# A change to a kernel

A Trainium2 kernel in Tile. Each change is traced through the code before it is run; then its result is given, and at the end why.

## The inputs

From the reference program:

~~~python
D_MODEL = 2048
BATCH = 1
SEQ = 512
DEPTH = 1
CHUNK = 64
D_MIX = D_MODEL
D_CONV = D_MIX // 2
CONV_GROUPS = 8
CONV_WIDTH = 3
D_GLA_V = D_MIX - D_CONV
GLA_HEADS = 4
GLA_DV = D_GLA_V // GLA_HEADS
GLA_DK = GLA_DV // 2
D_GLA_K = GLA_HEADS * GLA_DK
GATE_RANK = 16
GATE_NORMALIZER = 16.0
D_FF = 4 * D_MODEL
EPS = 1e-6
IN_SIZES = (D_CONV, D_CONV, D_CONV, D_GLA_K, D_GLA_K, D_GLA_V, D_GLA_V, GATE_RANK)
D_IN = sum(IN_SIZES)
kernel_name = "hymba_conv_gla_sqrelu_block"
_drawn_inputs = setup_inputs
def setup_inputs(seed: int = 0) -> dict:
    key = jax.random.key(seed)
    ks = jax.random.split(key, 14)
    f32 = jnp.float32
    nrm = lambda k, shape, s: jax.random.normal(k, shape, f32) * s
    gain = lambda k, shape: 1.0 + 0.02 * jax.random.normal(k, shape, f32)
    return {
        "x": jax.random.normal(ks[0], (BATCH, SEQ, D_MODEL), f32),
        "norm1_g": gain(ks[1], (DEPTH, D_MODEL)),
        "w_in": nrm(ks[2], (DEPTH, D_MODEL, D_IN), D_MODEL ** -0.5),
        "w_gate_up": nrm(ks[3], (DEPTH, GATE_RANK, D_GLA_K), GATE_RANK ** -0.5),
        "b_gate": nrm(ks[4], (DEPTH, D_GLA_K), 0.1),
        "conv_w": nrm(ks[5], (DEPTH, D_CONV, CONV_WIDTH), CONV_WIDTH ** -0.5),
        "conv_norm_g": gain(ks[6], (DEPTH, D_CONV)),
        "gla_norm_g": gain(ks[7], (DEPTH, GLA_DV)),
        "w_out": nrm(ks[8], (DEPTH, D_MIX, D_MODEL), D_MIX ** -0.5),
        "norm2_g": gain(ks[9], (DEPTH, D_MODEL)),
        "w_ff1": nrm(ks[10], (DEPTH, D_MODEL, D_FF), D_MODEL ** -0.5),
        "w_ff2": nrm(ks[11], (DEPTH, D_FF, D_MODEL), D_FF ** -0.5),
        "norm_f_g": gain(ks[12], (D_MODEL,)),
    }
def setup_inputs(seed=0):
    import zlib
    import numpy as np
    out = dict(_drawn_inputs(seed))
    spreads = {}
    factors = {'b_gate': 3.608,
     'conv_norm_g': 4.672,
     'gla_norm_g': 7.89,
     'norm2_g': 3.511,
     'norm_f_g': 2.913}
    for name, (base, spread) in spreads.items():
        noise = np.random.default_rng([zlib.crc32(name.encode()), seed]).standard_normal(out[name].shape)
        drawn = base * np.exp(spread * noise) if base else spread * noise
        out[name] = __import__('jax').numpy.asarray(drawn.astype(out[name].dtype))
    for name, factor in factors.items():
        out[name] = (out[name] * factor).astype(out[name].dtype)
    return out
~~~

## The kernel

This version passes the check below. Parts that the changes do not touch are left out, as marked.

~~~python
from contextlib import ExitStack
import concourse.bass as bass
import concourse.tile as tile
from concourse import mybir
from concourse.masks import make_identity
from concourse._compat import with_exitstack
F32 = mybir.dt.float32
F32R = mybir.dt.float32r
AF = mybir.ActivationFunctionType
ALU = mybir.AluOpType
PSUM = bass.MemoryType.PSUM
P = 128
SEQ = 512
D = 2048
NT = SEQ // P
KT = D // P
D_CONV = 1024
NG = 8
HEADS = 4
DK = 128
DV = 256
CHUNK = 64
NCHUNK = SEQ // CHUNK
RANK = 16
D_FF = 4 * D
EPS = 1e-6
UNIT = 1056
HALF = SEQ // 2
NPAIR = D_FF // (2 * P)
FORMS = (1, 5, 7, 3, 6, 2, 4)
RAWS = 4
ORDERS = ((1, 3, 2, 5, 7, 6, 4), (1, 6, 5, 3, 7, 2, 4))
NCB = 6
Q0, K0, V0, O0, A0 = 3072, 3584, 4096, 5120, 6144
@with_exitstack
def hymba_kernel(
    ctx, tc, x, x_t, w_low, w_v, w_pairs, w_feat, w_gate, conv_w, conv_g, g1, g2, gla_g, gf,
    w_out, w_out_tail, w_ff1, w_ff2, w_ff2_short, w_ff2_last, out,
):
    nc = tc.nc
    V, S, T, G = nc.vector, nc.scalar, nc.tensor, nc.gpsimd
    const = ctx.enter_context(tc.tile_pool(name="const", bufs=1))
    act = ctx.enter_context(tc.tile_pool(name="act", bufs=1))
    wp = ctx.enter_context(tc.tile_pool(name="wp", bufs=2))
    front = ctx.enter_context(ExitStack())
    ps = front.enter_context(tc.tile_pool(name="ps", bufs=1, space=PSUM))
    def bank(name, tag="mm"):
        return ps.tile([P, 512], F32, name=name, tag=tag, bufs={"mm": 4, "aux": 2, "one": 2}[tag])
    def const_tile(name, shape, dt=F32):
        return const.tile(shape, dt, name=name, tag=name)
    def unit(src, n, name, pieces=1, before=None):
        raw = wp.tile([P, UNIT], F32, name=f"raw_{name}", tag="raw", bufs=RAWS)
        hi = wp.tile([P, UNIT], F32R, name=f"hi_{name}", tag="hi", bufs=3)
        lo = wp.tile([P, UNIT], F32R, name=f"lo_{name}", tag="lo", bufs=3)
        m = n // pieces
        for p in range(pieces):
            c = slice(p * m, (p + 1) * m)
            if before:
                before(p)
            nc.sync.dma_start(raw[:, c], src[:, c])
            S.copy(hi[:, c], raw[:, c])
            V.tensor_tensor(out=lo[:, c], in0=raw[:, c], in1=hi[:, c].bitcast(F32), op=ALU.subtract)
        return hi, lo
    def mm3(dst, l, r, start, stop):
        T.matmul(dst, l[0], r[0], start=start, stop=False)
        T.matmul(dst, l[0], r[1], start=False, stop=False)
        T.matmul(dst, l[1], r[0], start=False, stop=stop)
    def slot(name, i, shape):
        return act.tile(shape, F32R, name=name, tag=f"s{i}")
    pair_tiles = {}
    def parts(name, kt):
        if kt % 2 == 0 or (name, kt // 2) not in pair_tiles:
            pair_tiles[name, kt // 2] = [
                slot(f"{name}{p}_{kt // 2}", kt // 2 + 8 * n, [P, 2, SEQ]) for n, p in enumerate("hl")
            ]
        return [t[:, kt % 2, :] for t in pair_tiles[name, kt // 2]]
    def split_scaled(src, g, name, kt):
        hi, lo = parts(name, kt)
        S.activation(hi, src, AF.Copy, scale=g)
        V.scalar_tensor_tensor(out=lo, in0=src, scalar=g, in1=hi.bitcast(F32), op0=ALU.mult, op1=ALU.subtract)
        return hi, lo
    def split(src, name, kt, into=None):
        hi, lo = into or parts(name, kt)
        S.copy(hi, src)
        V.tensor_tensor(out=lo, in0=src, in1=hi.bitcast(F32), op=ALU.subtract)
        return hi, lo
    def rsqrt_of(dst, a, pool, name):
        t = pool.tile(list(a.shape), F32, name=f"t_{name}", tag=f"rs_t{a.shape[1]}", bufs=1)
        if a.shape[1] == SEQ:
            S.activation(dst, a, AF.Abs_reciprocal_sqrt)
            for _ in range(2):
                S.activation(t, dst, AF.Square)
                V.scalar_tensor_tensor(out=t, in0=t, scalar=0.5, in1=a, op0=ALU.mult, op1=ALU.mult)
                V.scalar_tensor_tensor(out=dst, in0=t, scalar=1.5, in1=dst, op0=ALU.subtract, op1=ALU.mult)
            return
        S.activation(dst, a, AF.Sqrt)
        V.reciprocal(dst, dst)
        V.scalar_tensor_tensor(out=t, in0=dst, scalar=-0.5, in1=dst, op0=ALU.mult, op1=ALU.mult)
        V.tensor_tensor(out=t, in0=t, in1=a, op=ALU.mult)
        V.scalar_tensor_tensor(out=dst, in0=t, scalar=1.5, in1=dst, op0=ALU.add, op1=ALU.mult)
    def sum_parts(dst, w, hl):
        T.matmul(dst, w, hl[0], start=True, stop=False)
        T.matmul(dst, w, hl[1], start=False, stop=True)
    def mean_eps(a, ss, n):
        V.tensor_scalar(out=a, in0=ss, scalar1=1.0 / n, scalar2=EPS, op0=ALU.mult, op1=ALU.add)
    g1t = const_tile("g1t", [P, KT])
    nc.gpsimd.dma_start(g1t, g1)
    warm = const_tile("warm", [P, 1])
    V.memset(warm, 1.0)
    S.activation(warm, warm, AF.Copy, scale=warm)
    ident = const_tile("ident", [P, P])
    make_identity(nc, ident)
    g2t = const_tile("g2t", [P, KT])
    cgt = const_tile("cgt", [P, NG])
    cwt = const_tile("cwt", [P, 3 * NG])
    for t, s in ((g2t, g2), (cgt, conv_g), (cwt, conv_w)):
# ... lines 117 to 124 left out
    onesr = const_tile("onesr", [P, P], F32R)
# ... lines 126 to 130 left out
        base=0, channel_multiplier=1,
# ... lines 132 to 138 left out
    V.memset(block[CHUNK:, 1:2], 1.0 / 16.0)
    def feature_major(wsrc, src, name, hook=None):
        b = bank(f"fm_{name}")
        for kt in range(KT):
            if kt % 8 == 0:
                h, l = unit(wsrc[:, kt * P : (kt + 8) * P], 1024, f"{name}_{kt}")
            c = slice(kt % 8 * P, (kt % 8 + 1) * P)
            mm3(b, (h[:, c], l[:, c]), src[kt], kt == 0, kt == KT - 1)
            if hook:
                hook(kt)
        return b
    def token_major(src, wsrc, w0, nunit, ncol, ktu, name, put, hook=None, before=None, ready=()):
        bs = [bank(f"tm_{name}{i}") for i in range(NT)]
        last = nunit * ktu - 1
# ... lines 153 to 168 left out
    def load_quarters(src, i0, n, name):
        raws = []
        for q in range(4):
            raw = wp.tile([P, UNIT], F32, name=f"raw_{name}{q}", tag="raw", bufs=RAWS)
            nc.sync.dma_start(raw[:, :n], src[i0 + q])
            raws.append(raw[:, :n])
        return raws
    def split_w(src, n, name):
        hi = wp.tile([P, UNIT], F32R, name=f"hi_{name}", tag="hi", bufs=3)
        lo = wp.tile([P, UNIT], F32R, name=f"lo_{name}", tag="lo", bufs=3)
        S.copy(hi[:, :n], src)
        V.tensor_tensor(out=lo[:, :n], in0=src, in1=hi[:, :n].bitcast(F32), op=ALU.subtract)
        return hi, lo
    def plus(in0, in1, n, name, into=None):
        w = into
        if w is None:
            w = sums[-1].tile([P, 1024], F32, name=f"w_{name}", tag="w", bufs=2)[:, :n]
        V.tensor_tensor(out=w, in0=in0, in1=in1, op=ALU.add)
        return w
# ... lines 188 to 190 left out
        def parts_of(f):
            if f in (5, 6) and 1 not in w:
                w[1] = plus(b11, b12, n, f"{name}5")
                w["early"] = f == 6
            if f == 6:
                w[3] = plus(w[1], b21, n, f"{name}6", None if w["early"] else w[1])
            if f == 4:
                w[4] = plus(w[3], b22, n, f"{name}4", w[3])
            if f == 7:
                w[7] = plus(b11, b21, n, f"{name}7")
            v = {1: b12, 3: b21, 2: b22, 5: w.get(1), 6: w.get(3), 4: w.get(4), 7: w.get(7)}[f]
            return split_w(v, n, f"{name}{f}")
        return parts_of
    keep = front.enter_context(ExitStack())
    kp = keep.enter_context(tc.tile_pool(name="kp", bufs=1))
    kk = kp.tile([P, NT, 512], F32, name="kk", tag="kk")
    alow = kp.tile([P, NT, RANK], F32, name="alow", tag="alow")
    ss1 = kp.tile([P, NT, 2], F32, name="ss1", tag="ss1")
    a1 = kp.tile([P, NT], F32, name="a1", tag="a1")
    r1sq = kp.tile([P, NT], F32, name="r1sq", tag="r1sq")
    def along_free(dst, col, factor, name, pool):
        b = bank(f"{name}_ps", "one")
        d = None
        for i in range(NT + 1):
            if i:
                T.matmul(b[:, (i - 1) * P : i * P], onesg, d, start=True, stop=True)
            if i < NT:
                d = pool.tile([P, P], F32, name=f"{name}_d{i}", tag="diag", bufs=1)
                V.tensor_scalar_mul(d, ident, col[:, i : i + 1])
                yield
        S.activation(dst, b, AF.Copy, scale=factor)
    v_keep = [tc.dram_tile([P, NT, DV], F32, name=f"v_keep{h}") for h in range(HEADS)]
    og_keep = [tc.dram_tile([P, 2, SEQ], F32, name=f"og_keep{h}") for h in range(HEADS)]
    q_keep = [tc.dram_tile([P, 2, SEQ], F32, name=f"q_keep{h}") for h in range(HEADS // 2)]
    cb_keep = [tc.dram_tile([P, 2, SEQ], F32, name=f"cb_keep{h}") for h in range(NCB // 2)]
    u = []
    w_ready = []
    yt = [None] * KT
    banks_taken = [0]
    def next_bank(name):
        tag = ("mm", "mm", "mm", "mm", "aux", "aux", "one", "one")[banks_taken[0] % 8]
        banks_taken[0] += 1
        return bank(name, tag)
    with tc.tile_pool(name="mb", bufs=1) as mb:
        sums.append(mb)
        uforms = [{} for _ in range(KT // 2)]
        xp = [None] * (KT // 2)
        def x_pair(p):
            tag = ("b4", "b4", "w")[p % 3]
            xp[p] = mb.tile([P, 2, SEQ], F32, name=f"xt_{p}", tag=tag, bufs={"b4": 4, "w": 2}[tag])
            return xp[p]
        def load_u(p):
            part = x_pair(p)
            nc.sync.dma_start(part, x_t[:, 2 * p : 2 * p + 2, :])
            for m in range(2):
                S.activation(part[:, m, :], part[:, m, :], AF.Copy, scale=g1t[:, 2 * p + m : 2 * p + m + 1])
                u.append(parts("u", 2 * p + m))
            hi, lo = pair_tiles["u", p]
            S.copy(hi, part)
            V.tensor_tensor(out=lo, in0=part, in1=hi.bitcast(F32), op=ALU.subtract)
        def load_first(kt):
            part = (xp[kt // 2] if kt % 2 else x_pair(kt // 2))[:, kt % 2, :]
            nc.sync.dma_start(part, x_t[:, kt, :])
            S.activation(part, part, AF.Copy, scale=g1t[:, kt : kt + 1])
            u.append(split(part, "u", kt))
        def u_forms(p):
            b = xp[p].rearrange("p a (b c) -> p (a b) c", b=2)
            t75, t63 = (
                mb.tile([P, 2, HALF], F32, name=f"uf{n}_{p}", tag=("q", "t", "x", "v")[p % 2 * 2 + n]) for n in range(2)
# ... lines 260 to 265 left out
            hi, lo = (mb.tile([P, 4, HALF], F32R, name=f"U{q}{p}", tag=f"U{q}{p}") for q in "hl")
# ... lines 267 to 303 left out
        def norm1():
            for i in range(NT):
                for c in range(2):
                    xi = mb.tile([P, D // 2], F32, name=f"x_{i}{c}", tag="b4", bufs=4)
                    nc.gpsimd.dma_start(xi, x[i * P : (i + 1) * P, c * (D // 2) : (c + 1) * (D // 2)])
                    S.activation(xi, xi, AF.Square, accum_out=ss1[:, i, c : c + 1])
                    yield
            V.tensor_reduce(out=a1, in_=ss1, op=ALU.add, axis=mybir.AxisListType.X)
            mean_eps(a1, a1, D)
            rsqrt_of(r1, a1, mb, "r1")
            V.tensor_tensor(out=r1sq, in0=r1, in1=r1, op=ALU.mult)
            yield from along_free(r1b, r1, float(P), "r1b", mb)
        steps1 = norm1()
        def project_v(n):
            dst = {f: next_bank(f"v_{n}{f}") for f in ORDERS[1]}
            had = {}
            def value(f, name, in1, kind):
                t = mb.tile([P, 2, HALF], F32, name=f"{name}_{n}", tag=name)
                V.tensor_tensor(out=t, in0=dst[f].rearrange("p (a b) -> p a b", a=2), in1=in1, op=kind)
                had[name] = t
            def block(f, q, in1, kind):
                t = mb.tile([P, 2, HALF], F32, name=f"c{q}_{n}", tag="b4", bufs=4)
                V.tensor_tensor(out=t, in0=dst[f].rearrange("p (a b) -> p a b", a=2), in1=in1, op=kind)
                nc.gpsimd.dma_start(v_keep[2 * n + q % 2][:, q // 2 * 2 : q // 2 * 2 + 2, :], t)
            for grp in range(2):
                forms = block_forms(w_v, 4 * (2 * n + grp), 1024, f"v{n}{grp}")
                for f in ORDERS[grp]:
# ... lines 331 to 345 left out
                    if f == 1:
                        had["q"] = mb.tile([P, 2, HALF], F32, name=f"q_{n}", tag="q")
# ... lines 348 to 363 left out
        for _ in steps1:
            pass
        def feature_pair(g, name):
            forms = block_forms(w_pairs, 4 * g, 1024, name)
            def product(f, dst, start):
                hi, lo = forms(f)
                for p in range(KT // 2):
                    c = slice(p * P, (p + 1) * P)
                    sh, sl = uforms[p][f]
                    for m, (l, r) in enumerate(((hi, sh), (hi, sl), (lo, sh))):
                        T.matmul(
                            dst[:, :HALF], l[:, c], r, start=start and p == m == 0,
                            stop=p == KT // 2 - 1 and m == 2, skip_group_check=True,
                        )
            def half(tag):
                return mb.tile([P, HALF], F32, name=f"{tag}_{name}", tag=tag)
            ba, bc, bd, bb, be = (next_bank(f"{k}_{name}") for k in "acdbe")
            y = mb.tile([P, 2, SEQ], F32, name=f"y_{name}", tag="b4", bufs=4)
            product(1, ba, True)
            q1 = half("q")
            S.copy(q1, ba[:, :HALF])
            product(5, bc, True)
            q5 = half("x")
            S.copy(q5, bc[:, :HALF])
            product(7, bd, True)
            product(3, bc, False)
            product(6, bb, True)
            u_ = half("t")
            V.tensor_tensor(out=u_, in0=bb[:, :HALF], in1=q1, op=ALU.subtract)
            v_ = half("v")
            V.tensor_tensor(out=v_, in0=bd[:, :HALF], in1=u_, op=ALU.add)
            V.tensor_tensor(out=y[:, 0, :HALF], in0=bc[:, :HALF], in1=u_, op=ALU.add)
            V.tensor_tensor(out=y[:, 0, HALF:], in0=q5, in1=v_, op=ALU.add)
            product(2, ba, False)
            product(4, be, True)
            S.copy(y[:, 1, :HALF], ba[:, :HALF])
            V.tensor_tensor(out=y[:, 1, HALF:], in0=be[:, :HALF], in1=v_, op=ALU.subtract)
            return y
        for g in range(HEADS):
            y = feature_pair(g, f"og{g}")
            V.tensor_tensor(
                out=y, in0=y, in1=r1b.rearrange("p (a b) -> p a b", a=1).to_broadcast([P, 2, SEQ]), op=ALU.mult
            )
            S.activation(y, y, AF.Silu)
            nc.gpsimd.dma_start(og_keep[g], y)
        for g in range(2):
            nc.gpsimd.dma_start(q_keep[g], feature_pair(HEADS + g, f"q{g}"))
        for g in range(NCB // 2):
            nc.gpsimd.dma_start(cb_keep[g], feature_pair(HEADS + 2 + g, f"cb{g}"))
    with tc.tile_pool(name="mix", bufs=1, reuse_waits="tile") as mix:
        def wide(name, tag, bufs=1):
            return mix.tile([P, NT, 512], F32, name=name, tag=tag, bufs=bufs)
        r1sb = mix.tile([P, SEQ], F32, name="r1sb", tag="r1sb")
        eab = mix.tile([P, SEQ], F32, name="eab", tag="eab")
        graw = mix.tile([96, 512], F32, name="graw", tag="cv")
        g3 = mix.tile([96, 512], F32R, name="g3", tag="ca")
        kd = [kk, wide("kk_odd", "kk2")]
        al3 = mix.tile([P, NT, 96], F32R, name="al3", tag="al3")
        alt = mix.tile([96, SEQ], F32R, name="alt", tag="up")
        dec_ps = bank("dec", "one")
        dec = mix.tile([P, HEADS * NCHUNK], F32, name="dec_s", tag="dec_s")
        def gate_alt():
            b = bank("altr", "aux")
            for i in range(NT):
                T.transpose(b[:96, i * P : (i + 1) * P], al3[:, i, :].bitcast(F32), ident)
            S.copy(alt, b[:96, :])
        mag = wide("mag", "og0")
        ls = wide("ls", "og1")
        def gate_in(i):
            b = bank(f"lg_{i}", "aux")
            T.matmul(b, alt[:, i * P : (i + 1) * P], g3, start=True, stop=True)
            S.activation(mag[:, i, :], b, AF.Abs)
            V.tensor_scalar_min(ls[:, i, :], b, 0.0)
        def gate_log():
            S.activation(mag, mag, AF.Exp, scale=-1.0)
            S.activation(mag, mag, AF.Ln, bias=1.0)
            V.tensor_tensor(out=ls, in0=ls, in1=mag, op=ALU.subtract)
        def gate_decay(i):
            hl = [mix.tile([P, 512], F32R, name=f"ls{p}_{i}", tag=f"{'hc'[i % 2]}{p}") for p in "hl"]
# ... lines 443 to 445 left out
            t = mix.tile([P, 512], F32, name=f"ge_{i}", tag="ha")
# ... lines 447 to 462 left out
        def load_head(h):
            vv = mix.tile([P, NT, DV], F32, name=f"vv_{h}", tag="vv", bufs=3)
            nc.gpsimd.dma_start(vv, v_keep[h])
            qt = mix.tile([P, SEQ], F32, name=f"q_{h}", tag="q", bufs=3)
            nc.gpsimd.dma_start(qt, q_keep[h // 2][:, h % 2, :])
            vq[h] = vv, qt
        og = []
        def gate_setup():
# ... lines 471 to 486 left out
            )
        def gates():
            yield from (None,) * 10
            gate_setup()
            yield from (None,) * 6
            gate_alt()
            yield from along_free(eab, a1, float(P) * EPS, "eab", mix)
            V.tensor_copy(g3, graw)
            V.tensor_tensor(out=g3[32:64], in0=graw[32:64], in1=g3[32:64].bitcast(F32), op=ALU.subtract)
            yield from (None,) * 3
            for i in range(NT):
                gate_in(i)
                yield
            gate_log()
            yield from (None,) * 20
            for i in range(NT):
                gate_decay(i)
                yield from (None,) * 4
            og.extend(wide(f"og_{n}", f"og{n}") for n in range(2))
            for h in range(HEADS):
                nc.gpsimd.dma_start(og[h // 2][:, h % 2 * 2 : h % 2 * 2 + 2, :], og_keep[h])
        def gla(h):
            state = [None]
            o = [bank(f"o_{h}{d}", "aux") for d in range(2)]
            if h + 2 < HEADS:
                load_head(h + 2)
            vv, qt = vq[h]
            for c in range(NCHUNK):
                i = c // 2
                kv = bank(f"kv_{c}{h}", "one")
                T.matmul(
                    kv[:, :DV], kd[c % 2][:, i, h * DK : (h + 1) * DK], vv[:, i, :],
                    start=True, stop=True,
                )
                st = mix.tile([P, DV], F32, name=f"st_{c}{h}", tag="st", bufs=4)
                if c == 0:
                    V.tensor_copy(st, kv[:, :DV])
                else:
                    V.scalar_tensor_tensor(
                        out=st, in0=state[0], scalar=dec[:, h * NCHUNK + c : h * NCHUNK + c + 1],
                        in1=kv[:, :DV], op0=ALU.mult, op1=ALU.add,
                    )
                state[0] = st
                yield from (None,) * 4
                t = slice(c * CHUNK, (c + 1) * CHUNK)
                for d in range(2):
                    T.matmul(
                        o[d][:, t], st[:, d * P : (d + 1) * P], qt[:, t], start=True, stop=True,
                        skip_group_check=True,
                    )
            sq = [mix.tile([P, SEQ], F32, name=f"osq_{h}{d}", tag=f"hs{d}") for d in range(2)]
            for d in range(2):
                S.activation(sq[d], o[d], AF.Square)
            V.tensor_tensor(out=sq[0], in0=sq[0], in1=sq[1], op=ALU.add)
            hl = [mix.tile([P, SEQ], F32R, name=f"os{p}_{h}", tag=f"h{p}") for p in "hl"]
            split(sq[0], None, None, hl)
            yield from (None,) * 8
            m = bank(f"om_{h}", "one")
            sum_parts(m, onesr, hl)
            a = mix.tile([P, SEQ], F32, name=f"oa_{h}", tag="ha")
            V.scalar_tensor_tensor(out=a, in0=m, scalar=0.5 / DK, in1=eab, op0=ALU.mult, op1=ALU.add)
            rs = mix.tile([P, SEQ], F32, name=f"ors_{h}", tag="hs1")
            rsqrt_of(rs, a, mix, f"o{h}")
            for d in range(2):
                k = 2 * h + d
                g = og[k // 4][:, k % 4, :]
                t = mix.tile([P, SEQ], F32, name=f"oy_{k}", tag="hs0")
                V.scalar_tensor_tensor(
                    out=t, in0=o[d], scalar=glag[:, d : d + 1], in1=rs, op0=ALU.mult, op1=ALU.mult
                )
                V.tensor_tensor(out=g, in0=t, in1=g, op=ALU.mult)
            yield
        yraw = []
        def conv(j, hook, hook_last):
            if j % 4 == 0:
                yraw.append(wide(f"y_{j}", "yr", bufs=2))
            if j < NCB:
                cb = mix.tile([P, SEQ], F32, name=f"cb_{j}", tag="cb", bufs=2)
                nc.gpsimd.dma_start(cb, cb_keep[j // 2][:, j % 2, :])
            n = 2 * j + max(0, j - NCB)
            b = feature_major(w_feat[n], u, f"cc{j}", hook)
            cc = mix.tile([P, SEQ], F32, name=f"cc_{j}", tag="cc")
            V.tensor_tensor(out=cc, in0=b, in1=r1sb, op=ALU.mult)
            b = feature_major(w_feat[n + 1], u, f"ch{j}", hook)
            up = mix.tile([P, SEQ + 2], F32, name=f"up_{j}", tag="up")
            V.memset(up[:, 0:2], 0.0)
            V.tensor_tensor(out=up[:, 2:], in0=b, in1=cc, op=ALU.mult)
            cv = mix.tile([P, SEQ], F32, name=f"cv_{j}", tag="cv")
            w = lambda k: cwt[:, 3 * j + k : 3 * j + k + 1]
            S.activation(cv, up[:, 0:SEQ], AF.Copy, scale=w(0))
            for k in (1, 2):
                V.scalar_tensor_tensor(
                    out=cv, in0=up[:, k : k + SEQ], scalar=w(k), in1=cv, op0=ALU.mult, op1=ALU.add
                )
            if j >= NCB:
                cb = feature_major(w_feat[n + 2], u, f"cb{j}", hook_last)
            V.tensor_tensor(out=cv, in0=cb, in1=cv, op=ALU.mult)
            sq = mix.tile([P, SEQ], F32, name=f"csq_{j}", tag="cc")
            S.activation(sq, cv, AF.Square)
            hl = [mix.tile([P, SEQ], F32R, name=f"cs{p}_{j}", tag=f"c{p}") for p in "hl"]
            split(sq, None, None, hl)
            def norm():
                m = bank(f"cm_{j}", "one")
                sum_parts(m, onesr, hl)
                a = mix.tile([P, SEQ], F32, name=f"ca_{j}", tag="ca")
                V.tensor_tensor(out=a, in0=m, in1=eab, op=ALU.add)
                rs = mix.tile([P, SEQ], F32, name=f"crs_{j}", tag="up")
                rsqrt_of(rs, a, mix, f"c{j}")
                V.scalar_tensor_tensor(
                    out=yraw[j // 4][:, j % 4, :], in0=cv, scalar=cgt[:, j : j + 1], in1=rs,
                    op0=ALU.mult, op1=ALU.mult,
                )
            return norm
        def y_conv(j):
            yt[8 + j] = split(yraw[j // 4][:, j % 4, :], "y", 8 + j)
        def y_last(kt):
            if kt < 8:
                yt[kt] = split(og[kt // 4][:, kt % 4, :], "y", kt)
            elif kt < 15:
                y_conv(kt - 8)
            if kt in (5, 9):
                w_ready.append(unit(w_out[len(w_ready)], 1024, f"ready{kt}"))
        def all_steps():
            yield from gates()
            for h in range(HEADS):
                yield from gla(h)
                yield from (None,) * 6
        steps = all_steps()
        norm = None
        for j in range(NG):
            calls = [0]
            def hook(kt):
                if calls[0] == 18 and norm:
                    norm()
                calls[0] += 1
                next(steps, None)
            norm = conv(j, hook, y_last if j == NG - 1 else hook)
            if j == NG - 2:
                for _ in steps:
                    pass
        norm()
        y_conv(NG - 1)
    keep.close()
    a_keep = [tc.dram_tile([7, P, 4, HALF], F32, name=f"a_keep{q}") for q in range(8)]
    a_parts = {q: [tc.dram_tile([4, P, 4, HALF], F32R, name=f"a_{e}{q}") for e in "hl"] for q in range(0, 8, 2)}
    a_last = tc.dram_tile([2, P, 4, HALF], F32, name="a_last")
    c_keep = [[tc.dram_tile([P, 2, HALF], F32, name=f"c_keep{n}{q}") for q in range(4)] for n in range(4)]
    sums.append(ctx.enter_context(tc.tile_pool(name="wt", bufs=1, reuse_waits="tile")))
    hf = ctx.enter_context(tc.tile_pool(name="hf", bufs=1))
    late = ExitStack()
    res = late.enter_context(tc.tile_pool(name="res", bufs=1))
    chunks = [slice(0, 512), slice(512, 1024), slice(1024, 1536), slice(1536, 1792), slice(1792, 2048)]
    xs = [
        [res.tile([P, c.stop - c.start], F32, name=f"xr_{n}{i}", tag=f"x{n}{i}") for i in range(NT)]
        for n, c in enumerate(chunks)
    ]
    for n, c in enumerate(chunks):
        for i in range(NT):
            nc.gpsimd.dma_start(xs[n][i], x[i * P : (i + 1) * P, c])
    ss2 = const_tile("ss2", [P, NT, 5])
    r2 = const_tile("r2", [P, NT])
    wide_forms = {}
    hforms = [{} for _ in range(KT // 2)]
    PLACES = {7: 0, 5: 1, 3: 2, 1: 3, 6: 5, 2: 6, 4: 7}
    def h_pair(p, pool):
        h = pool.tile([P, 8, HALF], F32, name=f"h_{p}", tag="h", bufs=1)
# ... lines 653 to 665 left out
        V.tensor_tensor(out=h[:, 5, :], in0=h[:, 3, :], in1=h[:, 1, :], op=ALU.subtract)
        V.tensor_tensor(out=h[:, 2, :], in0=h[:, 6, :], in1=h[:, 5, :], op=ALU.subtract)
        if p < 4:
            if p == 0:
                for n, f in enumerate(FORMS):
                    wide_forms[f] = [
                        hf.tile([P, 4, HALF], F32R, name=f"S{q}{f}", tag=f"h{2 * n + m}") for m, q in enumerate("hl")
# ... lines 673 to 678 left out
        for e, (a, b) in enumerate(((0, 4), (5, 8))):
            hi, lo = (
                act.tile([P, 4, HALF], F32R, name=f"S{q}{p}{e}", tag=f"s{2 * (p - 4) + e + 8 * m}")
# ... lines 682 to 690 left out
    with tc.tile_pool(name="n2", bufs=1) as n2:
        def out_chunk(n, wsrc, w0, nunit, ncol, ktu, hook, ready=()):
            def put(i, b):
                xc = xs[n][i]
                V.tensor_tensor(out=xc, in0=b[:, :ncol], in1=xc, op=ALU.add)
                sq = bank(f"sq2_{n}{i}", "one")
                S.activation(sq[:, :ncol], xc, AF.Square, accum_out=ss2[:, i, n : n + 1])
                for c in range(chunks[n].start, chunks[n].stop, HALF):
                    keep_x = c_keep[c % 1024 // HALF][i // 2 * 2 + c // 1024]
                    nc.gpsimd.dma_start(keep_x[:, i % 2, :], xc[:, c - chunks[n].start :][:, :HALF])
            token_major(yt, wsrc, w0, nunit, ncol, ktu, f"op{n}", put, hook, None, ready)
        def pairs_at(at):
            return lambda j: [h_pair(p, n2) for p in at.get(j, ())]
# ... lines 704 to 712 left out
        a2 = n2.tile([P, NT], F32, name="a2", tag="a2")
        V.tensor_reduce(out=a2, in_=ss2, op=ALU.add, axis=mybir.AxisListType.X)
# ... lines 715 to 717 left out
        V.tensor_tensor(out=r2, in0=r2, in1=a2, op=ALU.mult)
        V.tensor_tensor(out=r2, in0=r2, in1=r2, op=ALU.mult)
    late.close()
    front.close()
    fb = ctx.enter_context(tc.tile_pool(name="fb", bufs=1, space=PSUM, reuse_waits="tile"))
    def fbank(name):
        return fb.tile([P, 512], F32, name=name, tag="fb", bufs=8)
    stage = ctx.enter_context(tc.tile_pool(name="stage", bufs=1, reuse_waits="tile"))
    PLACE = {1: 0, 2: 1, 4: 2, 7: 3, 5: 4, 6: 5, 3: 6}
    first = [(hf, f"h{n}") for n in range(14)]
    second = [(act, f"s{k + 8 * m}") for e in range(2) for k in range(e, 8, 2) for m in range(2)]
    def in_slot(slot, name, dt=F32R):
        return slot[0].tile([P, 4, HALF], dt, name=name, tag=slot[1])
    aforms = {}
    raw_forms = {}
    def form_load(blk, grp, k):
        f = ORDERS[grp][k]
        if grp == 0 and PLACE[f] > 2:
            aforms[blk, 0, f] = [in_slot(first[2 * k + e], f"a{'hl'[e]}{blk}0{f}") for e in range(2)]
            for dst, src in zip(aforms[blk, 0, f], a_parts[2 * blk]):
                nc.gpsimd.dma_start(dst, src[PLACE[f] - 3])
            return
        m = 2 if (blk, grp) == (3, 1) else 4
        name = f"st_{blk}{grp}{f}"
        raw = stage.tile([P, 4, HALF], F32, name=name, tag="st", bufs=4)
        nc.gpsimd.dma_start(raw[:, :m, :], a_keep[2 * blk + grp][PLACE[f]][:, :m, :])
        raw_forms[blk, grp, k] = raw
    def form_split(blk, grp, k):
        f = ORDERS[grp][k]
        raw = raw_forms[blk, grp, k]
# ... lines 748 to 755 left out
        V.tensor_tensor(out=lo[:, :m, :], in0=raw[:, :m, :], in1=hi[:, :m, :].bitcast(F32), op=ALU.subtract)
        aforms[blk, grp, f] = hi, lo
    AGENDA_FIRST = (
# ... lines 759 to 761 left out
    AGENDA = (
# ... lines 763 to 771 left out
        for p, _, what, g, k in sorted(todo, key=lambda t: t[:2]):
            agenda.setdefault((8 * blk - 2 + p // 7, p % 7), []).append((what, blk, g, k))
    def on_agenda(*key):
        for what, *args in agenda.get(key, ()):
            what(*args)
    with tc.tile_pool(name="f1", bufs=1, reuse_waits="tile") as f1:
        for g in range(NPAIR):
            forms = block_forms(w_ff1, 4 * g, 1024, f"f1_{g}") if g else first_forms
            def product(f, dst, start, pairs=range(8)):
                if g or f not in ready:
                    ready[f] = forms(f)
# ... lines 783 to 794 left out
            def half(name, bufs=2):
                return f1.tile([P, HALF], F32, name=f"{name}_{g}", tag=name, bufs=bufs)
            ba, bc, bd, bb, be = (fbank(f"f1{k}_{g}") for k in "acdbe")
            y = f1.tile([P, 8, HALF], F32, name=f"y_{g}", tag="y", bufs=2)
# ... lines 799 to 843 left out
            hi = stage.tile([P, 4, HALF], F32R, name=f"yh_{g}", tag="st", bufs=4)
# ... lines 845 to 850 left out
    with tc.tile_pool(name="ff", bufs=1, reuse_waits="tile") as ff:
        def product2(blk, grp, f, m, dst, hi, lo):
            ah, al = aforms[blk, grp, f]
            for k in range(m):
                c = slice(k * HALF, (k + 1) * HALF)
                for i in range(2):
                    t = slice(i * P, (i + 1) * P)
                    d = dst[:, i * HALF : (i + 1) * HALF]
                    for e, (l, r) in enumerate(((ah, hi), (ah, lo), (al, hi))):
                        T.matmul(
                            d, l[:, k, t], r[:, c], start=grp == k == i == e == 0,
                            stop=grp == 1 and k == m - 1 and e == 2, skip_group_check=True,
                        )
        def evict(blk, n, f, dst, had):
            p = dst[f].rearrange("p (a b) -> p a b", a=2)
            def value(name, in0, in1, kind, bufs):
                t = ff.tile([P, 2, HALF], F32, name=f"{name}_{blk}{n}", tag=name[0], bufs=bufs)
                V.tensor_tensor(out=t, in0=in0, in1=in1, op=kind)
                return t
            def block(q, in0, in1, kind):
                t = value(f"c{q}", in0, in1, kind, 4)
                for i in range(2):
                    k = q // 2 * 2 + i
                    S.activation(t[:, i, :], t[:, i, :], AF.Copy, scale=r2[:, k : k + 1])
                nc.gpsimd.dma_start(c_keep[n][q], t, accum_op=ALU.add)
            if f == 1:
                had["q"] = ff.tile([P, 2, HALF], F32, name=f"q_{blk}{n}", tag="q", bufs=1)
# ... lines 878 to 892 left out
        def load_x(n):
            for i in range(NT):
                for c in range(2):
                    nc.gpsimd.dma_start(x3t[i][c][:, n, :], c_keep[n][i // 2 * 2 + c][:, i % 2, :])
# ... lines 897 to 919 left out
        slots = first + second[:7]
        taken = [0]
        def next_slot(name):
            taken[0] += 1
            return in_slot(slots[taken[0] - 1], name)
        def pair_split(src, name):
            hi, lo = next_slot(f"{name}h"), next_slot(f"{name}l")
            S.copy(hi, src)
            V.tensor_tensor(out=lo, in0=src, in1=hi.bitcast(F32), op=ALU.subtract)
            return hi, lo
        w2 = {}
        def last_weights(n):
            for j in range(2):
                raw = wp.tile([P, UNIT], F32, name=f"raw_e{n}{j}", tag="raw", bufs=RAWS)
                nc.sync.dma_start(raw[:, :1024], w_ff2_last[2 * n + j])
                hi, lo = pair_split(raw[:, :1024].rearrange("p (a b) -> p a b", a=4), f"w{n}{j}")
                for e in range(2):
                    w2[n, 2 * j + e] = [t[:, 2 * e : 2 * e + 2, :].rearrange("p a b -> p (a b)") for t in (hi, lo)]
# ... lines 938 to 941 left out
        for g in range(2):
            raw = stage.tile([P, 4, HALF], F32, name=f"st_e{g}", tag="st", bufs=4)
# ... lines 944 to 949 left out
        gft = [stage.tile([P, 4, HALF], F32, name=f"gft{c}", tag="st", bufs=4) for c in range(2)]
# ... lines 951 to 954 left out
        ss3 = ff.tile([P, NT, 4], F32, name="ss3", tag="ss3")
        def flat(t, n):
            return t[n // 2][:, 2 * (n % 2) : 2 * (n % 2) + 2, :].rearrange("p a b -> p (a b)")
        for i in range(NT):
# ... lines 959 to 961 left out
            for n in order:
# ... lines 963 to 969 left out
                sq = ff.tile([P, 2, HALF], F32, name=f"sq3_{n}{i}", tag="c", bufs=4)
# ... lines 971 to 973 left out
            a3 = ff.tile([P, 1], F32, name=f"a3_{i}", tag="a3", bufs=2)
            r3 = ff.tile([P, 1], F32, name=f"r3_{i}", tag="r3", bufs=2)
# ... lines 976 to 982 left out
            V.scalar_tensor_tensor(
                out=x3[3], in0=x3[3], scalar=r3, in1=flat(gft, 3), op0=ALU.mult, op1=ALU.mult
            )
            for n in (2, 0, 3, 1):
                nc.sync.dma_start(out[t, cs[n]], x3[n])
def laid_out(inputs):
    import numpy as np
    get = lambda n: np.ascontiguousarray(inputs[n])
    def units(w, ktu, ncol):
        k, n = w.shape
        w = w.reshape(k // (P * ktu), ktu, P, n // ncol, ncol).transpose(3, 0, 2, 1, 4)
        return np.ascontiguousarray(w).reshape(-1, P, ktu * ncol)
    w = get("w_in")[0]
    t0 = np.concatenate([w[:, A0:], w[:, K0:V0]], axis=1)
    feat = []
    for j in range(NG):
        for base in (D_CONV, 2 * D_CONV) + (0,) * (j >= NCB):
            feat.append(w[:, base + j * P : base + (j + 1) * P])
    wo = np.concatenate([get("w_out")[0][1024:], get("w_out")[0][:1024]])
    ff2 = get("w_ff2")[0]
    def quarters(w, m):
        w = w.reshape(m, 2, P, 2, 4, HALF).transpose(4, 1, 3, 2, 0, 5).reshape(4, 4, P, m * HALF)
        return w[:, [1, 0, 2, 3]]
    f2 = np.stack([quarters(ff2[1024 * q : 1024 * (q + 1)], 4) for q in range(7)])
    f2_full = np.concatenate([f2[:6].reshape(3, 2, 4, 4, P, 1024).transpose(0, 2, 1, 3, 4, 5).reshape(-1, P, 1024),
                              f2[6].reshape(-1, P, 1024)])
    def feature_pairs(w):
        n = w.shape[1] // (2 * P)
        w = w.reshape(8, 2, P, n, 2, P).transpose(3, 1, 4, 2, 0, 5).reshape(n, 4, P, 8 * P)
        return np.ascontiguousarray(w[:, [1, 0, 2, 3]]).reshape(4 * n, P, 8 * P)
    wv = w[:, V0:O0].reshape(2, 4, 2, P, 2, 2, HALF).transpose(4, 0, 2, 5, 3, 1, 6).reshape(4, 4, P, 4 * HALF)
    return {
        "x": get("x")[0],
        "x_t": get("x")[0].T.reshape(KT, P, SEQ).transpose(1, 0, 2),
        "w_low": units(t0, 4, 264),
        "w_v": np.ascontiguousarray(wv[:, [1, 0, 2, 3]]).reshape(-1, P, 4 * HALF),
        "w_pairs": feature_pairs(np.concatenate([w[:, O0:A0], w[:, Q0:K0], w[:, : NCB * P]], axis=1)),
        "w_feat": units(np.concatenate(feat, axis=1), 16, 128),
        "w_gate": np.concatenate([get("w_gate_up")[0], get("b_gate")], axis=0),
        "conv_w": get("conv_w")[0].reshape(NG, P, 3).transpose(1, 0, 2).reshape(P, 3 * NG),
        "conv_g": get("conv_norm_g")[0].reshape(NG, P).T,
        "g1": get("norm1_g")[0].reshape(KT, P).T,
        "g2": get("norm2_g")[0].reshape(KT, P).T,
        "gla_g": get("gla_norm_g")[0].reshape(2, P).T,
        "gf": get("norm_f_g")[None],
        "w_out": units(wo[:, :1536], 2, 512),
        "w_out_tail": units(wo[:, 1536:], 4, HALF),
        "w_ff1": feature_pairs(get("w_ff1")[0]),
        "w_ff2": f2_full,
        "w_ff2_short": quarters(ff2[7168:7680], 2).reshape(-1, P, 512),
        "w_ff2_last": units(ff2[7680:], 2, 512),
    }
def build(nc, shapes):
    args = [nc.dram_tensor(f"in_{n}", s, F32, kind="ExternalInput").ap() for n, s in shapes.items()]
    args.append(nc.dram_tensor("out_0", (SEQ, D), F32, kind="ExternalOutput").ap())
    with tile.TileContext(nc) as tc:
        hymba_kernel(tc, *args)
def kernel(**inputs):
    import numpy as np
    import concourse.bacc as bacc
    from concourse.bass_utils import run_bass_kernel_spmd
    arrays = {n: np.ascontiguousarray(a) for n, a in laid_out(inputs).items()}
    nc = bacc.Bacc("TRN2", target_bir_lowering=False, num_devices=1, dynamic_dma_scratch_size=8192)
    build(nc, {n: a.shape for n, a in arrays.items()})
    r = run_bass_kernel_spmd(nc, [{f"in_{n}": a for n, a in arrays.items()}], core_ids=[0])
    return r.results[0]["out_0"][None]
~~~

## The check

Each version is built for the chip and then run in the instruction-level simulator with its race detector on. The run must end, and the outputs must be finite and agree with the reference within bounds. A version can fail by a data race, a semaphore race, a deadlock, NaN or inf, wrong values, a read of memory that it has not written, or a refusal by the build. The simulator fills memory that was never written with NaN and refuses most reads of bytes that still belong to an earlier tile. Tile gives a tile its slot at its first write; tiles of one tag take their slots in the order in which the code first writes them, while other ready work may be reordered; a deadlock over slots is found when the kernel is built. The race detector takes semaphore waits and drains, with what follows from them, as order. Queue order serves between TensorE's matmuls and transposes, except in the row-tile case below; on another engine it does not order a compute instruction's write after an earlier compute instruction's read, whatever the distance. It also counts as data races, when nothing orders them, two engines on one PSUM bank and 32-partition quadrant, reads included; two matmuls from different row tiles of one tiling mode into one bank and quadrant; and two Pool instructions in which different Q7 cores both read or both write the same 16 partitions, the cores being counted from each operand's start partition. A wait on an engine's compute instruction covers its earlier compute instructions. Most reads of SBUF or PSUM bytes last written under another tensor's name are refused, padding included.

## Change 1, to the kernel above

~~~diff
--- before.py
+++ after.py
@@ -30,7 +30,7 @@
 FORMS = (1, 5, 7, 3, 6, 2, 4)
 RAWS = 4
 ORDERS = ((1, 3, 2, 5, 7, 6, 4), (1, 6, 5, 3, 7, 2, 4))
-NCB = 6
+NPRE = 2
 Q0, K0, V0, O0, A0 = 3072, 3584, 4096, 5120, 6144
 @with_exitstack
 def hymba_kernel(
@@ -88,10 +88,9 @@
         t = pool.tile(list(a.shape), F32, name=f"t_{name}", tag=f"rs_t{a.shape[1]}", bufs=1)
         if a.shape[1] == SEQ:
             S.activation(dst, a, AF.Abs_reciprocal_sqrt)
-            for _ in range(2):
-                S.activation(t, dst, AF.Square)
-                V.scalar_tensor_tensor(out=t, in0=t, scalar=0.5, in1=a, op0=ALU.mult, op1=ALU.mult)
-                V.scalar_tensor_tensor(out=dst, in0=t, scalar=1.5, in1=dst, op0=ALU.subtract, op1=ALU.mult)
+            S.activation(t, dst, AF.Square)
+            V.scalar_tensor_tensor(out=t, in0=t, scalar=-0.5, in1=a, op0=ALU.mult, op1=ALU.mult)
+            V.scalar_tensor_tensor(out=dst, in0=t, scalar=1.5, in1=dst, op0=ALU.add, op1=ALU.mult)
             return
         S.activation(dst, a, AF.Sqrt)
         V.reciprocal(dst, dst)
@@ -222,7 +221,8 @@
     v_keep = [tc.dram_tile([P, NT, DV], F32, name=f"v_keep{h}") for h in range(HEADS)]
     og_keep = [tc.dram_tile([P, 2, SEQ], F32, name=f"og_keep{h}") for h in range(HEADS)]
     q_keep = [tc.dram_tile([P, 2, SEQ], F32, name=f"q_keep{h}") for h in range(HEADS // 2)]
-    cb_keep = [tc.dram_tile([P, 2, SEQ], F32, name=f"cb_keep{h}") for h in range(NCB // 2)]
+    cb_keep = [tc.dram_tile([P, 2, SEQ], F32, name=f"cb_keep{h}") for h in range(NG // 2)]
+    ch_keep = [[tc.dram_tile([P, 2, SEQ], F32, name=f"{n}_keep{h}") for h in range(NPRE // 2)] for n in ("cc", "ch")]
     u = []
     w_ready = []
     yt = [None] * KT
@@ -399,27 +399,36 @@
             S.copy(y[:, 1, :HALF], ba[:, :HALF])
             V.tensor_tensor(out=y[:, 1, HALF:], in0=be[:, :HALF], in1=v_, op=ALU.subtract)
             return y
-        for g in range(HEADS):
-            y = feature_pair(g, f"og{g}")
+        def times_r1(y):
             V.tensor_tensor(
                 out=y, in0=y, in1=r1b.rearrange("p (a b) -> p a b", a=1).to_broadcast([P, 2, SEQ]), op=ALU.mult
             )
+        for g in range(HEADS):
+            y = feature_pair(g, f"og{g}")
+            times_r1(y)
             S.activation(y, y, AF.Silu)
             nc.gpsimd.dma_start(og_keep[g], y)
-        for g in range(2):
-            nc.gpsimd.dma_start(q_keep[g], feature_pair(HEADS + g, f"q{g}"))
-        for g in range(NCB // 2):
-            nc.gpsimd.dma_start(cb_keep[g], feature_pair(HEADS + 2 + g, f"cb{g}"))
+        g0 = HEADS
+        for n in range(2):
+            for g in range(NPRE // 2):
+                y = feature_pair(g0, f"c{'ch'[n]}{g}")
+                times_r1(y)
+                nc.gpsimd.dma_start(ch_keep[n][g], y)
+                g0 += 1
+        for keep_to in (*q_keep, *cb_keep):
+            nc.gpsimd.dma_start(keep_to, feature_pair(g0, f"p{g0}"))
+            g0 += 1
     with tc.tile_pool(name="mix", bufs=1, reuse_waits="tile") as mix:
         def wide(name, tag, bufs=1):
             return mix.tile([P, NT, 512], F32, name=name, tag=tag, bufs=bufs)
         r1sb = mix.tile([P, SEQ], F32, name="r1sb", tag="r1sb")
         eab = mix.tile([P, SEQ], F32, name="eab", tag="eab")
-        graw = mix.tile([96, 512], F32, name="graw", tag="cv")
-        g3 = mix.tile([96, 512], F32R, name="g3", tag="ca")
+        temps = mix.tile([P, NT, 512], F32R, name="temps", tag="yr", bufs=2)
+        graw = mix.tile([96, 512], F32, name="graw", tag="ha")
+        g3 = temps[:96, 1, :]
         kd = [kk, wide("kk_odd", "kk2")]
         al3 = mix.tile([P, NT, 96], F32R, name="al3", tag="al3")
-        alt = mix.tile([96, SEQ], F32R, name="alt", tag="up")
+        alt = temps[:96, 2, :]
         dec_ps = bank("dec", "one")
         dec = mix.tile([P, HEADS * NCHUNK], F32, name="dec_s", tag="dec_s")
         def gate_alt():
@@ -557,20 +566,33 @@
                 V.tensor_tensor(out=g, in0=t, in1=g, op=ALU.mult)
             yield
         yraw = []
-        def conv(j, hook, hook_last):
+        def conv(j, hook, hook_last, before_last):
             if j % 4 == 0:
                 yraw.append(wide(f"y_{j}", "yr", bufs=2))
-            if j < NCB:
+            def tiles():
                 cb = mix.tile([P, SEQ], F32, name=f"cb_{j}", tag="cb", bufs=2)
                 nc.gpsimd.dma_start(cb, cb_keep[j // 2][:, j % 2, :])
-            n = 2 * j + max(0, j - NCB)
-            b = feature_major(w_feat[n], u, f"cc{j}", hook)
-            cc = mix.tile([P, SEQ], F32, name=f"cc_{j}", tag="cc")
-            V.tensor_tensor(out=cc, in0=b, in1=r1sb, op=ALU.mult)
-            b = feature_major(w_feat[n + 1], u, f"ch{j}", hook)
-            up = mix.tile([P, SEQ + 2], F32, name=f"up_{j}", tag="up")
-            V.memset(up[:, 0:2], 0.0)
+                return cb, mix.tile([P, SEQ], F32, name=f"cc_{j}", tag="hs0" if j < NPRE else "cc")
+            def up_tile():
+                up = mix.tile([P, SEQ + 2], F32, name=f"up_{j}", tag="up")
+                V.memset(up[:, 0:2], 0.0)
+                return up
+            if j < NPRE:
+                (cb, cc), up = tiles(), up_tile()
+                nc.gpsimd.dma_start(cc, ch_keep[0][j // 2][:, j % 2, :])
+                nc.gpsimd.dma_start(up[:, 2:], ch_keep[1][j // 2][:, j % 2, :])
+                yield from (None,) * 8
+                b = up[:, 2:]
+            else:
+                n = 2 * (j - NPRE)
+                b = feature_major(w_feat[n], u, f"cc{j}", hook)
+                cb, cc = tiles()
+                V.tensor_tensor(out=cc, in0=b, in1=r1sb, op=ALU.mult)
+                before_last()
+                b = feature_major(w_feat[n + 1], u, f"ch{j}", hook_last)
+                up = up_tile()
             V.tensor_tensor(out=up[:, 2:], in0=b, in1=cc, op=ALU.mult)
+            yield
             cv = mix.tile([P, SEQ], F32, name=f"cv_{j}", tag="cv")
             w = lambda k: cwt[:, 3 * j + k : 3 * j + k + 1]
             S.activation(cv, up[:, 0:SEQ], AF.Copy, scale=w(0))
@@ -578,25 +600,25 @@
                 V.scalar_tensor_tensor(
                     out=cv, in0=up[:, k : k + SEQ], scalar=w(k), in1=cv, op0=ALU.mult, op1=ALU.add
                 )
-            if j >= NCB:
-                cb = feature_major(w_feat[n + 2], u, f"cb{j}", hook_last)
+                yield
             V.tensor_tensor(out=cv, in0=cb, in1=cv, op=ALU.mult)
-            sq = mix.tile([P, SEQ], F32, name=f"csq_{j}", tag="cc")
+            sq = mix.tile([P, SEQ], F32, name=f"csq_{j}", tag="hs1" if j < NPRE else "cc")
             S.activation(sq, cv, AF.Square)
             hl = [mix.tile([P, SEQ], F32R, name=f"cs{p}_{j}", tag=f"c{p}") for p in "hl"]
+            yield
             split(sq, None, None, hl)
-            def norm():
-                m = bank(f"cm_{j}", "one")
-                sum_parts(m, onesr, hl)
-                a = mix.tile([P, SEQ], F32, name=f"ca_{j}", tag="ca")
-                V.tensor_tensor(out=a, in0=m, in1=eab, op=ALU.add)
-                rs = mix.tile([P, SEQ], F32, name=f"crs_{j}", tag="up")
-                rsqrt_of(rs, a, mix, f"c{j}")
-                V.scalar_tensor_tensor(
-                    out=yraw[j // 4][:, j % 4, :], in0=cv, scalar=cgt[:, j : j + 1], in1=rs,
-                    op0=ALU.mult, op1=ALU.mult,
-                )
-            return norm
+            yield from (None,) * 8
+            m = bank(f"cm_{j}", "one")
+            sum_parts(m, onesr, hl)
+            a = mix.tile([P, SEQ], F32, name=f"ca_{j}", tag="ca")
+            V.tensor_tensor(out=a, in0=m, in1=eab, op=ALU.add)
+            rs = mix.tile([P, SEQ], F32, name=f"crs_{j}", tag="up")
+            rsqrt_of(rs, a, mix, f"c{j}")
+            V.scalar_tensor_tensor(
+                out=yraw[j // 4][:, j % 4, :], in0=cv, scalar=cgt[:, j : j + 1], in1=rs,
+                op0=ALU.mult, op1=ALU.mult,
+            )
+            yield
         def y_conv(j):
             yt[8 + j] = split(yraw[j // 4][:, j % 4, :], "y", 8 + j)
         def y_last(kt):
@@ -606,25 +628,38 @@
                 y_conv(kt - 8)
             if kt in (5, 9):
                 w_ready.append(unit(w_out[len(w_ready)], 1024, f"ready{kt}"))
+        def in_turn(*gens):
+            for g in gens:
+                yield from g
         def all_steps():
-            yield from gates()
+            ahead = in_turn(*(conv(j, None, None, None) for j in range(NPRE)))
+            for _ in gates():
+                next(ahead, None)
+                yield
+            yield from ahead
             for h in range(HEADS):
                 yield from gla(h)
                 yield from (None,) * 6
         steps = all_steps()
-        norm = None
-        for j in range(NG):
-            calls = [0]
-            def hook(kt):
-                if calls[0] == 18 and norm:
-                    norm()
-                calls[0] += 1
+        rest = [iter(())]
+        calls = [0]
+        def hook(kt):
+            calls[0] += 1
+            next(steps, None)
+            if calls[0] % 2:
                 next(steps, None)
-            norm = conv(j, hook, y_last if j == NG - 1 else hook)
-            if j == NG - 2:
-                for _ in steps:
+            next(rest[0], None)
+        def flush():
+            for g in (steps, rest[0]):
+                for _ in g:
                     pass
-        norm()
+        for j in range(NPRE, NG):
+            last = j == NG - 1
+            g = conv(j, hook, y_last if last else hook, flush if last else lambda: None)
+            next(g)
+            rest[0] = g
+        for _ in rest[0]:
+            pass
         y_conv(NG - 1)
     keep.close()
     a_keep = [tc.dram_tile([7, P, 4, HALF], F32, name=f"a_keep{q}") for q in range(8)]
@@ -995,9 +1030,10 @@
     w = get("w_in")[0]
     t0 = np.concatenate([w[:, A0:], w[:, K0:V0]], axis=1)
     feat = []
-    for j in range(NG):
-        for base in (D_CONV, 2 * D_CONV) + (0,) * (j >= NCB):
+    for j in range(NPRE, NG):
+        for base in (D_CONV, 2 * D_CONV):
             feat.append(w[:, base + j * P : base + (j + 1) * P])
+    pairs = [w[:, O0:A0], *(w[:, c : c + NPRE * P] for c in (D_CONV, 2 * D_CONV)), w[:, Q0:K0], w[:, : NG * P]]
     wo = np.concatenate([get("w_out")[0][1024:], get("w_out")[0][:1024]])
     ff2 = get("w_ff2")[0]
     def quarters(w, m):
@@ -1016,7 +1052,7 @@
         "x_t": get("x")[0].T.reshape(KT, P, SEQ).transpose(1, 0, 2),
         "w_low": units(t0, 4, 264),
         "w_v": np.ascontiguousarray(wv[:, [1, 0, 2, 3]]).reshape(-1, P, 4 * HALF),
-        "w_pairs": feature_pairs(np.concatenate([w[:, O0:A0], w[:, Q0:K0], w[:, : NCB * P]], axis=1)),
+        "w_pairs": feature_pairs(np.concatenate(pairs, axis=1)),
         "w_feat": units(np.concatenate(feat, axis=1), 16, 128),
         "w_gate": np.concatenate([get("w_gate_up")[0], get("b_gate")], axis=0),
         "conv_w": get("conv_w")[0].reshape(NG, P, 3).transpose(1, 0, 2).reshape(P, 3 * NG),
~~~

### Trace

1. The hunks, in order.
- `NCB` becomes `NPRE = 2`.
- `rsqrt_of`: one Newton step for two; tag `rs_t512`.
- DRAM: `cb_keep` grows to 4 tiles; `ch_keep` is new.
- Pool `mb`: `times_r1`; 12 `feature_pair` calls for 9, index `g0`.
- Pool `mix`: `temps` (tag `yr`, F32R) holds `g3` and `alt`; `graw` moves to tag `ha`.
- `conv` becomes a generator; j = 0, 1 load from `ch_keep`, with tags `hs0`, `hs1`; `cb` always comes from `cb_keep`; the norm is inlined (tags `ch`, `cl`, `ca`, `up`, PSUM tag `one`).
- `all_steps`, `hook`, `flush`: new interleaving.
- `laid_out`: `feat` and `pairs` reordered.

2. Left out: `block_forms`, `gate_setup`, most of `gate_decay`, the writer of `r1sb`, part of `along_free`'s constants. Nothing below is assumed of them.

3. Indices. `pairs` has 1024 + 256 + 256 + 512 + 1024 columns, 12 pairs of 256. Pairs 0-3 are og, `g0` = 4 is cc, 5 is ch, 6-7 go to `q_keep`, 8-11 to `cb_keep`. `feat` holds 12 blocks; `n = 2 * (j - NPRE)` gives 0, 1 for j = 2 and 10, 11 for j = 7. `cb_keep[j // 2]` reaches index 3 of 4. All match.

4. Scaling. Is `times_r1` on both cc and ch the same as one `r1sb`? `cb` is unscaled and `a = m + eab` with `eab` built from `a1 * EPS`, where `a1` is 1/r1². A norm of r1·cv with EPS equals a norm of cv with EPS/r1², so `cv` lacks exactly one of its three factors r1 and carries two. `r1b` is r1 along the free axis, as its use before `Silu` needs. Two `times_r1` give r1². Consistent.

5. Newton step. `t = (y² · -0.5) · a`, `dst = (t + 1.5) · y`, which is y(1.5 - 0.5·a·y²), positive sign. A relative error e becomes about 1.5e². The Trainium skill does not say how exact `Abs_reciprocal_sqrt` is; a start good to 1e-4 ends near 1e-8.

6. Step count of `gates()`: steps 1-10 idle, 11 `gate_setup`, 17 `gate_alt`, 17-20 the four yields of `along_free`, 21 `S.activation(dst, b, ...)` writes `eab` and `g3` is written, 24-27 `gate_in`, 28 `gate_log`, 48, 52, 56, 60 `gate_decay(0..3)`, 64 the og loads and the start of `gla(0)`.

7. `conv(0)` inside `ahead`: step 1 DMAs, 9 `up`, 10-11 `cv`, 12 `sq`, 13 `split`, 13-20 idle, 21 `V.tensor_tensor(out=a, in0=m, in1=eab)`. Is `eab` read unwritten? In `for _ in gates(): next(ahead, None)` the gates part of step 21 runs first, so the write is traced before the read, with no step to spare. `conv(1)` runs 22 (DMAs), 30, 31-33, 34 (`split`), 42 (norm).

8. New operands. `up[:, 0:2]` gets the memset and `up[:, 2:]` the DMA, so all 514 columns are written. `out=up[:, 2:], in0=b` is an exact in-place SBUF operand, with `cc` on the same start partition. `temps[:96, 2, :]` is written by `S.copy(alt, b[:96, :])`, `temps[:96, 1, :]` by `V.tensor_copy(g3, graw)`; `gate_in` reads only those two ranges, under that name, as F32R.

9. Tags with short lives.
- `yr`, 2 slots: `temps` (17-27), `y_0` (from 21); `y_4` takes the slot of `temps`.
- `ha`: `graw` ends at 21, `ge_0` starts at 48.
- `hs0`: `cc_0` 1-9, `cc_1` 22-30; `hs1`: `csq_0` 12-13, `csq_1` 33-34; `gla` comes after 64.
- `up`: `up_0`, `crs_0` (21), `up_1` (22), `crs_1` (42), then `up_2`.
- `cb`, 2 slots: `cb_2` is written after step 24, `cb_0` ended at 12.
- `one`, 2 slots: `eab_ps` ends at 21, `cm_0` 21, `cm_1` 42.
No tag grows, so SBUF use is unchanged.

10. Hooks. Odd calls take two steps, even calls one: 16 hooks are 24 steps, 32 are 48. The rest of `conv(2)` runs in hooks 33-44: `cv_2` at 33, `csq_2` at 35, `split` into `ch`/`cl` at 36 (after step 54), `sum_parts` at 44 (after step 66). `cc_3` follows hook 48 and `up_3` hook 64, after `csq_2` and `crs_2` end.

11. Suspicion: `gate_decay` uses tag `f"{'hc'[i % 2]}{p}"`, one slot each. i = 1 (step 52, hook 35) precedes `cs_2`. i = 3 (step 60, hook 40) falls between the write of `cs_2` and its reader. So the split of `ls_3` must wait for `sum_parts(m, onesr, hl)` of j = 2, traced later. Tile may move that ready work forward; a cycle arises only if `cm_2` depends on `ls_3`.

12. What does `cm_2` need? Its data, `cs_2`, comes from `cv_2` only. Its slot in `one` must follow earlier first writes in that tag. Printed between steps 60 and 66: `kv_00` at step 64; `kv_10` comes at 68. `kv_00` reads `kd[0][:, 0, 0:128]` and `vv[:, 0, :]`, token tile 0, and is freed by `V.tensor_copy(st, kv[:, :DV])`, which for `c == 0` does not read `dec`. Even with `dec_ps` holding one slot, the other passes `kv_00` then `cm_2`. The printed lines give no cycle. The left-out body of `gate_decay(3)` could add one, and it cannot be read.

13. Later trips. j = 3 splits at hook 68, about step 102, beyond all `gate_decay` calls; `gla` uses `hh`/`hl`, not `ch`/`cl`. Banks `kv`, `om`, `cm` are each freed by a reader that does not depend on the other stream. `rs_t512` is written and read with no yield between.

14. Last trip. Steps needed: 63 + 4 × 47 = 251; hooks before `flush`: 5 × 32 + 16 = 176, or 264 steps. `before_last()` drains both generators before `y_last`, so `og` and `yraw` for j ≤ 6 are written when `y_last` reads them at kt = 0..14. `y_last` still rides the last reader of `u`, now `ch7`: the `y` pair for kt = 0 waits for the matmuls of kt = 1, which do not depend on it. `y_conv(7)` follows `for _ in rest[0]`.

15. Weighing. No fault is certain. The possible one is a slot deadlock from the `cs_2`/`ls_3` overlap; on the printed lines it is closed by `if c == 0: V.tensor_copy(st, kv[:, :DV])`, which frees the bank for `cm_2`. The riskiest new read, `in1=eab` at step 21, is closed by the order inside `for _ in gates(): next(ahead, None)`. The forecast is a pass, with deadlock at build as the next likeliest result.

Verdict before the run: it passes the check (chance of passing: 66 in 100).

### Result

The version passed the check.

## Why change 1 passed

A near version deadlocked:

~~~text
DeadlockException: Deadlock detected!
Tile up_0_4483 (needed by I-4484, InstMemset from kernel.py::576) is waiting for a slot of tag 'up' of pool 'mix' (bufs=1); all of that tag's slots are held by up_2_4467.
Tile cb_1_4605 (needed by I-4606, InstDMACopy from kernel.py::573) is waiting for a slot of tag 'cb' of pool 'mix' (bufs=2); all of that tag's slots are held by cb_0_4480, cb_2_4464.
Tile og_1_4849 (needed by I-4852, InstDMACopy from kernel.py::516) is waiting for a slot of tag 'og1' of pool 'mix' (bufs=1); all of that tag's slots are held by ls_4463.
[cut]
~~~

From that version to this one (the hunks that bear on the fault; one other is left out):

~~~diff
--- before.py
+++ after.py
@@ -570,10 +570,14 @@
             if j % 4 == 0:
                 yraw.append(wide(f"y_{j}", "yr", bufs=2))
-            cb = mix.tile([P, SEQ], F32, name=f"cb_{j}", tag="cb", bufs=2)
-            nc.gpsimd.dma_start(cb, cb_keep[j // 2][:, j % 2, :])
-            cc = mix.tile([P, SEQ], F32, name=f"cc_{j}", tag="cc")
-            up = mix.tile([P, SEQ + 2], F32, name=f"up_{j}", tag="up")
-            V.memset(up[:, 0:2], 0.0)
+            def tiles():
+                cb = mix.tile([P, SEQ], F32, name=f"cb_{j}", tag="cb", bufs=2)
+                nc.gpsimd.dma_start(cb, cb_keep[j // 2][:, j % 2, :])
+                return cb, mix.tile([P, SEQ], F32, name=f"cc_{j}", tag="hs0" if j < NPRE else "cc")
+            def up_tile():
+                up = mix.tile([P, SEQ + 2], F32, name=f"up_{j}", tag="up")
+                V.memset(up[:, 0:2], 0.0)
+                return up
             if j < NPRE:
+                (cb, cc), up = tiles(), up_tile()
                 nc.gpsimd.dma_start(cc, ch_keep[0][j // 2][:, j % 2, :])
                 nc.gpsimd.dma_start(up[:, 2:], ch_keep[1][j // 2][:, j % 2, :])
@@ -583,7 +587,9 @@
                 n = 2 * (j - NPRE)
                 b = feature_major(w_feat[n], u, f"cc{j}", hook)
+                cb, cc = tiles()
                 V.tensor_tensor(out=cc, in0=b, in1=r1sb, op=ALU.mult)
                 before_last()
                 b = feature_major(w_feat[n + 1], u, f"ch{j}", hook_last)
+                up = up_tile()
             V.tensor_tensor(out=up[:, 2:], in0=b, in1=cc, op=ALU.mult)
             yield
@@ -597,5 +603,5 @@
                 yield
             V.tensor_tensor(out=cv, in0=cb, in1=cv, op=ALU.mult)
-            sq = mix.tile([P, SEQ], F32, name=f"csq_{j}", tag="cc")
+            sq = mix.tile([P, SEQ], F32, name=f"csq_{j}", tag="hs1" if j < NPRE else "cc")
             S.activation(sq, cv, AF.Square)
             hl = [mix.tile([P, SEQ], F32R, name=f"cs{p}_{j}", tag=f"c{p}") for p in "hl"]
~~~

The place most open to breaking is the one-slot tag `up`, once `conv(0)` and `conv(1)` run as steps inside the hooks of `conv(2)`. Tile gives a tile its slot at its first write, in the order the code writes; this rule is the check's, and the message bears it out.

In the near version, `V.memset(up[:, 0:2], 0.0)` and the `cb` load stood at the head of `conv`. `next(g)` for j = 2 therefore wrote `up_2` and `cb_2` before the first hook started `conv(0)`. The message shows it: `up_0_4483` waits for the slot held by `up_2_4467`, and `cb_1_4605` waits behind `cb_0_4480` and `cb_2_4464`.

`up_2` is freed only by the taps into `cv_2`. The message is cut, but the printed lines close the cycle twice. In the one-slot tag `cv`, `cv_0` is written before `cv_2` and needs `up_0`. In the one-slot tag `cc`, `cc_0` holds the slot that `cc_2` needs until the product into `up_0` reads it, and `up_2` cannot be filled without `cc_2`. The `og_1_4849` line is likely a consequence. Such a deadlock is found at build and gives no program.

This version moves the writes. `cb, cc = tiles()` follows 16 hooks (step 24), after `cb_0` ends at step 12. `up = up_tile()` follows 32 hooks (step 48), after `crs_1` ends at step 42. The tags `"hs0" if j < NPRE` and `"hs1" if j < NPRE` keep j = 0, 1 off `cc`, which `cc_2` holds from step 24 to 48. That hazard alone was not run.

The trace in hindsight. Step 9 decided it: its order `up_0`, `crs_0`, `up_1`, `crs_1`, `up_2`, and `cb_2` after step 24, are what the near version lacked. Step 15 named other places as riskiest.

Step 9 also holds at "No tag grows, so SBUF use is unchanged": `temps` fits tag `yr` and `graw` fits tag `ha`. Only DRAM grows: `cb_keep` goes from 3 tiles to 4 and `ch_keep` adds 2.

Steps 4, 11 and 12 rested on left-out lines (the constants of `along_free`, the body of `gate_decay`), so step 2 is false at "Nothing below is assumed of them". The build settles the `cs_2`/`ls_3` overlap, and the simulator pass the single Newton step for these inputs; the chip was not run.

To carry over. When an earlier trip of a stage runs as a generator inside the hooks of a later trip, list each shared tag's first writes in traced order, memsets and loads included. Check that the later trip's tile does not take the last slot before the earlier trip's tiles have been written.
